# A change to a kernel

A Trainium2 kernel in Tile. Each change is traced through the code before it is run; then its result is given, and at the end why.

## The inputs

From the reference program:

~~~python
D_MODEL = 1024
BATCH = 1
SEQ = 1024
DEPTH = 1
MEM_LEN = 256
DIFF_HEADS = 8
DIFF_HEAD_DIM = 64
DIFF_WIDTH = DIFF_HEADS * 2 * DIFF_HEAD_DIM
Q_BLOCK = 128
RET_HEADS = 4
RET_KEY_DIM = 128
RET_VAL_DIM = 256
RET_QK_WIDTH = RET_HEADS * RET_KEY_DIM
RET_WIDTH = RET_HEADS * RET_VAL_DIM
RET_CHUNK = 128
LRU_WIDTH = D_MODEL
LRU_BLOCKS = 8
LRU_BLOCK_W = LRU_WIDTH // LRU_BLOCKS
CONV_WIDTH = 4
LRU_C = 8.0
N_BRANCH = 3
XA_HEADS = 4
XA_HEAD_DIM = 128
XA_WIDTH = XA_HEADS * XA_HEAD_DIM
D_FF = 4 * D_MODEL
IN_WIDTHS = (DIFF_WIDTH, DIFF_WIDTH, DIFF_WIDTH, RET_QK_WIDTH, RET_QK_WIDTH, RET_WIDTH, RET_WIDTH, LRU_WIDTH, LRU_WIDTH, N_BRANCH * D_MODEL)
IN_COLS = 3 * DIFF_WIDTH + 2 * RET_QK_WIDTH + 2 * RET_WIDTH + 2 * LRU_WIDTH + N_BRANCH * D_MODEL
kernel_name = 'hybrid_diffattn_retention_rglru_gated'
~~~

The reference program's inputs, by name, type and shape:

~~~text
x: float32 [1, 1024, 1024]
mem: float32 [1, 256, 1024]
norm_mix: float32 [1, 1024]
w_in: float32 [1, 1024, 11264]
diff_lq1: float32 [1, 64]
diff_lk1: float32 [1, 64]
diff_lq2: float32 [1, 64]
diff_lk2: float32 [1, 64]
diff_subln: float32 [1, 128]
lru_conv_w: float32 [1, 4, 1, 1024]
lru_conv_b: float32 [1, 1024]
lru_wa: float32 [1, 8, 128, 128]
lru_ba: float32 [1, 1024]
lru_wx: float32 [1, 8, 128, 128]
lru_bx: float32 [1, 1024]
lru_lambda: float32 [1, 1024]
w_branch: float32 [1, 3, 1024, 1024]
w_out: float32 [1, 1024, 1024]
norm_xattn: float32 [1, 1024]
norm_mem: float32 [1, 1024]
xa_wq: float32 [1, 1024, 512]
xa_wkv: float32 [1, 1024, 1024]
xa_wo: float32 [1, 512, 1024]
norm_mlp: float32 [1, 1024]
mlp_w1: float32 [1, 1024, 4096]
mlp_w2: float32 [1, 4096, 1024]
norm_final: float32 [1024]
~~~

## The kernel

This version passes the check below. Parts that the changes do not touch are left out, as marked.

~~~python
import math
from contextlib import ExitStack
import numpy as np
import concourse.bass as bass
import concourse.tile as tile
from concourse import mybir
F32 = mybir.dt.float32
F32R = mybir.dt.float32r
AF = mybir.ActivationFunctionType
ALU = mybir.AluOpType
AX = mybir.AxisListType
PSUM = bass.MemoryType.PSUM
DRAM = bass.MemoryType.DRAM
P = 128
S = 1024
D = 1024
KT = 8
HB = 512
MEM = 256
# ... lines 20 to 26 left out
NV = V_LAM + 8
def f32(ap):
    return ap.bitcast(F32)
class Split:
    def __init__(self, hi, lo):
        self.hi, self.lo = hi, lo
    def __getitem__(self, key):
        return Split(self.hi[key], self.lo[key])
# ... lines 35 to 41 stand in the diff
        nc.tensor.matmul(ps, lhsT=lhs.hi, rhs=rhs.lo, start=False, stop=False)
        nc.tensor.matmul(ps, lhsT=lhs.lo, rhs=rhs.hi, start=False, stop=stop)
    def mmk(self, ps, pairs):
        n = len(pairs)
        for i, (l, r) in enumerate(pairs):
            self.mm3(ps, l, r, i == 0, i == n - 1)
    def split(self, dst, src, lo_engine=None):
        ins = self.nc.scalar.copy(dst.hi, src)
        (lo_engine or self.nc.vector).tensor_tensor(dst.lo, src, f32(dst.hi), op=ALU.subtract)
        return ins
    def after(self, key, ins):
        prev = self.last.get(key)
        if prev is not None:
            self.tc.add_manual_dep(
# ... lines 56 to 88 stand in the diff
        return g
    def setup(self):
        nc, tc, a, ctx = self.nc, self.tc, self.a, self.ctx
        self.const = ctx.enter_context(tc.tile_pool(name="const", bufs=1))
        self.small = ctx.enter_context(tc.tile_pool(name="small", bufs=4))
        self.stage = ctx.enter_context(tc.tile_pool(name="stage", bufs=3))
        self.wpool = ctx.enter_context(tc.tile_pool(name="wpool", bufs=4))
        self.dram = ctx.enter_context(tc.tile_pool(name="dram", bufs=1, space=DRAM))
        self.ps = ctx.enter_context(tc.tile_pool(name="ps", bufs=2, space=PSUM))
# ... lines 98 to 103 stand in the diff
        self.ident, self.ones, self.tril, self.negm = (cm[:, i, :] for i in range(4))
        self.mhalf = self.const.tile([P, 8], F32, name="mhalf")
        nc.gpsimd.memset(self.mhalf, -0.5)
        self.vec = self.const.tile([P, NV], F32, name="vec")
        self.eps5 = self.const.tile([P, 1], F32, name="eps5")
# ... lines 109 to 117 stand in the diff
        nc.vector.tensor_reduce(l2, pr, axis=AX.X, op=ALU.add)
        nc.scalar.activation(l2, l2, AF.Exp)
        lam = sm.tile([1, 1], F32, name="lam")
        nc.vector.tensor_tensor(lam, l2[:, 0:1], l2[:, 1:2], op=ALU.subtract)
        nc.vector.tensor_scalar(lam, lam, -1.0, -(0.8 - 0.6), op0=ALU.mult, op1=ALU.add)
        lp = self.ps.tile([P, HB], F32, tag="mm", name="lp")
        nc.tensor.matmul(lp[:, 0:1], lhsT=self.ones[0:1, :], rhs=lam, start=True, stop=True)
        self.nlam = sm.tile([P, 1], F32, name="nlam")
        nc.vector.tensor_copy(self.nlam, lp[:, 0:1])
        self.sub8 = sm.tile([P, 1], F32, name="sub8")
        nc.vector.tensor_scalar(self.sub8, self.vec[:, V_SUB:V_SUB + 1], 1.0 - (0.8 - 0.6), None, op0=ALU.mult)
        lam8 = self.vec[:, V_LAM:V_LAM + 8]
        t = [sm.tile([P, 8], F32, name=f"sp{i}") for i in range(4)]
        nl, z, u, sr = t
        nc.vector.tensor_scalar(nl, lam8, -1.0, None, op0=ALU.mult)
        nc.vector.tensor_tensor(z, lam8, nl, op=ALU.max)
        nc.scalar.activation(z, z, AF.Exp, scale=-1.0)
        nc.vector.tensor_scalar(u, z, 2.0, None, op0=ALU.add)
        nc.vector.reciprocal(u, u)
        nc.vector.tensor_tensor(z, z, u, op=ALU.mult)
        nc.vector.tensor_tensor(u, z, z, op=ALU.mult)
        nterm = 9
        nc.vector.tensor_scalar(sr, u, 1.0 / (2 * nterm + 1), 1.0 / (2 * nterm - 1), op0=ALU.mult, op1=ALU.add)
        for k in range(nterm - 2, -1, -1):
            nc.vector.tensor_tensor(sr, sr, u, op=ALU.mult)
            nc.vector.tensor_scalar(sr, sr, 1.0 / (2 * k + 1), None, op0=ALU.add)
        nc.vector.tensor_tensor(sr, sr, z, op=ALU.mult)
        nc.vector.tensor_scalar(sr, sr, 2.0, None, op0=ALU.mult)
        nc.vector.tensor_scalar(nl, nl, 0.0, None, op0=ALU.max)
        nc.vector.tensor_tensor(sr, sr, nl, op=ALU.add)
        self.sp4 = sm.tile([P, 8], F32, name="sp4")
        self.spm8 = sm.tile([P, 8], F32, name="spm8")
        nc.vector.tensor_scalar(self.sp4, sr, 4.0, None, op0=ALU.mult)
# ... lines 151 to 172 stand in the diff
        ps = self.ps.tile([P, 2, 256], F32, tag="mm", name="psg")
        for j in range(2):
            self.mmk(ps[:, j, :], [(self.hs(2 * pr + j, kt), self.wg[kt // 4][:, kt % 4, :]) for kt in range(KT)])
        self.nc.scalar.activation(self.sg[h][:, 2 * pr:2 * pr + 2, :], ps, AF.Silu)
    def ret_proj(self, h, n, c):
# ... lines 178 to 180 left out
        ps = self.ps.tile([P, HB], F32, tag="mm", name="psq")
# ... lines 182 to 184 left out
        for j in range(2):
            w = self.rdec[:, n, h, j:j + 1]
            src = ps[:, j * P:(j + 1) * P]
# ... lines 188 to 194 left out
        ks = rp.tile([P, 2, P], F32R, tag="ks", name="ks", bufs=3)
# ... lines 196 to 198 left out
    def ret_trans(self, h, n, c):
        tp = self.rps.tile([P, 2, P], F32, tag="tp", name="tpr", bufs=2)
# ... lines 201 to 217 left out
            kv = self.rps.tile([P, 256], F32, tag="kv", name="kv")
# ... lines 219 to 228 left out
    def ret_out(self, h, n, c):
# ... lines 230 to 236 left out
        rs = self.small.tile([P, 1], F32, tag="rsr", name="rsr")
# ... lines 238 to 240 left out
        nc.vector.tensor_scalar(on, on, rs, None, op0=ALU.mult)
# ... lines 242 to 244 left out
        tpo = self.rps.tile([P, 2, P], F32, tag="tp", name="tpo", bufs=2)
# ... lines 246 to 253 left out
    def retention(self):
        self.ret_consts()
        stages = [self.ret_proj, self.ret_trans, self.ret_state, self.ret_out, self.ret_store]
        cs = [(h, n, {}) for h in range(4) for n in range(8)]
        for t in range(len(cs) + len(stages) - 1):
            if t < len(cs) and cs[t][1] == 0:
                for pr in range(4):
                    self.ret_gate(cs[t][0], pr)
            for k, f in enumerate(stages):
                if 0 <= t - k < len(cs):
# ... lines 264 to 269 stand in the diff
        self.sin = rp.tile([P, 8, P], F32, name="sin")
        self.rdec = rp.tile([P, 8, 4, 2], F32, name="rdec")
        nc.scalar.dma_start(self.rdec, a["rdec"])
# ... lines 273 to 279 stand in the diff
        vs = [Split(v[:, 0], v[:, 1]) for v in vs]
        self.vd[2 * pr], self.vd[2 * pr + 1] = vs
        for sp in range(4):
            ps = self.ps.tile([P, 2, 2, P], F32, tag="mm", name="psv")
            for j in range(2):
                self.mmk(ps[:, j].rearrange("p a b -> p (a b)"),
                         [(self.hs(2 * sp + j, kt), wv[kt // 4][:, kt % 4, :]) for kt in range(KT)])
# ... lines 287 to 294 left out
        for half in range(2):
            ps = self.ps.tile([P, HB], F32, tag="mm", name="psk")
# ... lines 297 to 302 left out
        for half in range(2):
            ps = self.ps.tile([P, HB], F32, tag="mm", name="psk")
# ... lines 305 to 317 left out
            sc = aps.tile([P, 2 * HB], F32, tag="sc", name="sc", bufs=2)
# ... lines 319 to 322 left out
            mx = self.small.tile([P, 1], F32, tag="mx", name="mx")
# ... lines 324 to 349 left out
            self.oTd = self.aps.tile([P, HB], F32, tag="oT", name="oT")
# ... lines 351 to 362 left out
        oT = self.oTd
# ... lines 364 to 367 left out
        nc.scalar.activation(sq, ms, AF.Ln, bias=self.eps5, scale=1.0 / P)
        nc.scalar.activation(sq, sq, AF.Exp, scale=-0.5)
        od = ap.tile([P, HB], F32, tag="od", name="od", bufs=2)
        nc.vector.scalar_tensor_tensor(od, oT, self.sub8, sq, op0=ALU.mult, op1=ALU.mult)
# ... lines 372 to 374 left out
        for _ in self.diff_v(0):
            pass
        for _ in self.diff_qk(0):
# ... lines 378 to 406 left out
        st = lp.tile([P, KT, P], F32, tag="lst", name="lst", bufs=1)
# ... lines 408 to 412 left out
    def lru(self, n, lp, lps):
        nc, a, vec = self.nc, self.a, self.vec
        col = lambda base, t=0: vec[:, base + 8 * t + n:base + 8 * t + n + 1]
        w = self.weight(a["w_lru"][n, 0], 8)
        lx = lp.tile([P, S + 3], F32, tag="lx", name="lx")
        nc.gpsimd.memset(lx[:, 0:3], 0.0)
        for half in range(2):
            ps = self.ps.tile([P, HB], F32, tag="mm", name="psl")
# ... lines 421 to 426 left out
        xs = lp.tile([P, 2, S], F32R, tag="xcs", name="xcs")
        xs = Split(xs[:, 0, :], xs[:, 1, :])
# ... lines 429 to 431 left out
        for half in range(2):
            ps = self.ps.tile([P, HB], F32, tag="mm", name="psl")
# ... lines 434 to 437 left out
        for dst, lw, vb in ((r, self.lwa, V_BA), (g, self.lwx, V_BX)):
            for half in range(2):
                sl = slice(half * HB, (half + 1) * HB)
# ... lines 441 to 444 left out
        nc.scalar.activation(t, r, AF.Tanh, scale=self.sp4[:, n:n + 1])
        nc.scalar.activation(r, r, AF.Exp, scale=self.spm8[:, n:n + 1])
# ... lines 447 to 453 left out
    def gates(self, count, pool, tag):
        nc = self.nc
        for _ in range(count):
            i = self.gate_order[self.n_gates]
            self.n_gates += 1
            w = self.weight(self.a["w_gate"][i], 8)
            for half in range(2):
                ps = self.ps.tile([P, HB], F32, tag="mm", name="psg")
                self.proj_T(w, half, ps)
                s = pool.tile([P, HB], F32, tag=tag, name="gs", bufs=2)
# ... lines 464 to 474 stand in the diff
                self.after("wdma", self.nc.sync.dma_start(st, src[kt * P:(kt + 1) * P, :]))
                self.after("wsplit", self.split(oT[kt], st, self.nc.gpsimd if kt % 2 else self.nc.vector))
                yield
        return oT, load()
    def branch(self, order, i, oT, bw, bps, nxt, first=0, mT=None):
        nc, a = self.nc, self.a
        for n in range(8):
            rows = slice(n * P, (n + 1) * P)
            grow = slice((i * 8 + n) * P, (i * 8 + n + 1) * P)
            wb = self.weight(a["w_br"][i * 8 + n], 8)
            for half in range(2):
                sl = slice(half * HB, (half + 1) * HB)
# ... lines 487 to 489 left out
                if order > 0:
                    pv = bw.tile([P, HB], F32, tag="pv", name="pv", bufs=3)
                    nc.sync.dma_start(pv, (self.acc0, self.acc1)[order - 1][rows, sl])
                ps = bps.tile([P, HB], F32, tag="b", name="psb", bufs=3)
                self.mmk(ps, [(wb[:, kt, :], oT[kt][:, sl]) for kt in range(KT)])
                y = bw.tile([P, HB], F32, tag="y", name="y", bufs=3)
                nc.vector.tensor_tensor(y, ps, sg, op=ALU.mult)
                if order > 0:
                    nc.vector.tensor_tensor(y, y, pv, op=ALU.add)
# ... lines 499 to 542 stand in the diff
            self.mmk(ps[:, 0:MEM], [(w[:, kt, :], hm[:, kt, :]) for kt in range(KT)])
            self.split(self.xK[:, h, :], ps[:, 0:MEM])
        w = [self.weight(a["w_xv"][u], 2) for u in range(4)]
        for m in range(2):
            ps = self.ps.tile([P, HB], F32, tag="mm", name="psxv")
            self.mmk(ps, [(hm[:, kt, m * P:(m + 1) * P], w[kt // 2][:, kt % 2, :]) for kt in range(KT)])
            self.split(self.xV[:, m, :], ps)
# ... lines 550 to 685 stand in the diff
                for st, _ in enumerate(self.norm_x(work, nps)):
                    if st == 1:
# ... lines 688 to 729 stand in the diff
    c = np.ascontiguousarray
    def units(w, kts):
        k, n = w.shape
        return c(w.reshape(k // (P * kts), kts, P, n).transpose(0, 2, 1, 3)).reshape(k // (P * kts), P, kts * n)
    def cols(w, width, kts):
        k, n = w.shape
# ... lines 736 to 741 left out
    dq, dk, dv, rq, rk, rv, rg, lx, ly, gt = (w[:, o[i]:o[i + 1]] for i in range(10))
    eo = lambda t: t.reshape(D, 4, 64, 2).transpose(0, 1, 3, 2).reshape(D, 4, P)
    ret = np.concatenate([eo(rq), eo(rk), rv.reshape(D, 4, 256)], axis=2).reshape(D, 4 * 512)
    col = lambda v: v.reshape(-1, P).T
    vec = np.concatenate([col(diff_subln[0]), col(lru_conv_w[0]), col(lru_conv_b[0]), col(lru_ba[0]), col(lru_bx[0]),
# ... lines 747 to 750 left out
    cs, sn = np.cos(phase), np.sin(phase)
# ... lines 752 to 787 left out
~~~

## The check

Each version is built for the chip and then run in the instruction-level simulator with its race detector on. The run must end, and the outputs must be finite and agree with the reference within bounds. A version can fail by a data race, a semaphore race, a deadlock, NaN or inf, wrong values, a read of memory that it has not written, or a refusal by the build. The simulator fills memory that was never written with NaN and refuses most reads of bytes that still belong to an earlier tile. Tile gives a tile its slot at its first write; tiles of one tag take their slots in the order in which the code first writes them, while other ready work may be reordered; a deadlock over slots is found when the kernel is built. The race detector takes semaphore waits and drains, with what follows from them, as order. Queue order serves between TensorE's matmuls and transposes, except in the row-tile case below; on another engine it does not order a compute instruction's write after an earlier compute instruction's read, whatever the distance. It also counts as data races, when nothing orders them, two engines on one PSUM bank and 32-partition quadrant, reads included; two matmuls from different row tiles of one tiling mode into one bank and quadrant; and two Pool instructions in which different Q7 cores both read or both write the same 16 partitions, the cores being counted from each operand's start partition. A wait on an engine's compute instruction covers its earlier compute instructions. Most reads of SBUF or PSUM bytes last written under another tensor's name are refused, padding included.

## Change 1, to the kernel above

~~~diff
--- before.py
+++ after.py
@@ -35,7 +35,7 @@
 class Kernel:
     def __init__(self, tc, a, out, ctx):
         self.tc, self.nc, self.a, self.out, self.ctx = tc, tc.nc, a, out, ctx
-        self.last = {}
+        self.last, self.put_off = {}, []
     def mm3(self, ps, lhs, rhs, start, stop):
         nc = self.nc
         nc.tensor.matmul(ps, lhsT=lhs.hi, rhs=rhs.hi, start=start, stop=False)
@@ -56,33 +56,41 @@
                 ins.ins, prev.ins.name, mybir.DependencyInfo(mybir.DependencyClass.NoSync, mybir.DependencyReason.DATA),
                 reason="program order")
         self.last[key] = ins
-    def weight(self, unit, kts, pool=None, tag="w", wbufs=2, dst=None):
+    def weight(self, unit, kts, pool=None, tag="w", wbufs=2, dst=None, lo=None):
         st = self.stage.tile([P, D], F32, tag="st", name="st")
         self.after("wdma", self.nc.sync.dma_start(st, unit))
         w = dst
         if dst is None:
             w = (pool or self.wpool).tile([P, 2, D], F32R, tag=tag, name=tag, bufs=None if pool is None else wbufs)
         s = Split(w[:, 0, :], w[:, 1, :])
-        self.after("wsplit", self.split(s, st, self.nc.gpsimd))
+        self.after("wsplit", self.split(s, st, lo or self.nc.gpsimd))
         return Split(*[p.rearrange("p (k c) -> p k c", k=kts) for p in (s.hi, s.lo)])
     def rstd(self, dst, src, scale, eps):
-        g = self.nc.gpsimd
-        g.tensor_scalar(dst, src, scale, eps, op0=ALU.mult, op1=ALU.add)
-        g.tensor_tensor(dst, dst, self.mhalf[:, : dst.shape[-1]], op=ALU.pow)
-    def norm_T(self, xt, gain, dst, work, psum, tag):
+        self.nc.vector.tensor_scalar(dst, src, scale, eps, op0=ALU.mult, op1=ALU.add)
+        self.nc.gpsimd.tensor_tensor(dst, dst, self.mhalf[:, : dst.shape[-1]], op=ALU.pow)
+    def norm_rows(self, xt, gain, work, bufs=2):
         nc = self.nc
-        xs = work.tile([P, D], F32, tag="xs", name="xs")
+        xs = work.tile([P, D], F32, tag="xs", name="xs", bufs=bufs)
         ss = self.small.tile([P, 1], F32, tag="ss", name="ss", bufs=4)
         nc.scalar.activation(xs, xt, AF.Square, accum_out=ss)
         rs = self.small.tile([P, 1], F32, tag="rs", name="rs", bufs=4)
         self.rstd(rs, ss, 1.0 / D, 1e-6)
         nc.vector.scalar_tensor_tensor(xs, xt, rs, gain, op0=ALU.mult, op1=ALU.mult)
+        return xs
+    def rows_T(self, xs, dst, psum):
         for q in range(2):
-            tp = psum.tile([P, 4, P], F32, tag=tag, name="tp", bufs=2)
+            tp = psum.tile([P, 4, P], F32, tag="tp", name="tp", bufs=2)
             for k in range(4):
                 kt = 4 * q + k
-                nc.tensor.transpose(tp[:, k, :], xs[:, kt * P:(kt + 1) * P], self.ident)
-            self.split(dst[:, 4 * q:4 * q + 4, :], tp)
+                self.nc.tensor.transpose(tp[:, k, :], xs[:, kt * P:(kt + 1) * P], self.ident)
+            self.split(dst[q], tp)
+    def later(self, f=None, depth=1):
+        if f is not None:
+            self.put_off.append(f)
+        while len(self.put_off) > (depth if f is not None else max(0, len(self.put_off) - 1)):
+            self.put_off.pop(0)()
+            if f is None:
+                break
     def gain(self, pool, row):
         g = pool.tile([P, D], F32, tag="gain", name="gain")
         self.nc.sync.dma_start(g, self.a["gains"][row:row + 1, :].partition_broadcast(P))
@@ -98,6 +106,7 @@
         dr = lambda n, shape: self.dram.tile(shape, F32, name=n)
         self.orT, self.odT, self.olT = dr("orT", [D, S]), dr("odT", [D, S]), dr("olT", [D, S])
         self.acc0, self.acc1, self.gsp = dr("acc0", [D, S]), dr("acc1", [D, S]), dr("gsp", [3 * D, S])
+        self.h1 = self.dram.tile([8, 7, P, 2, HB], F32, name="h1")
         self.x2, self.x3 = dr("x2", [S, D]), dr("x3", [S, D])
         cm = self.const.tile([P, 4, P], F32, name="cm")
         nc.scalar.dma_start(cm, a["cmat"])
@@ -109,9 +118,9 @@
         nc.gpsimd.memset(self.eps5, 1e-5)
     def scalars(self):
         nc, a, sm = self.nc, self.a, self.const
-        nc.scalar.dma_start(self.vec, a["vec"])
+        self.after("wdma", nc.sync.dma_start(self.vec, a["vec"]))
         lq = sm.tile([1, 4, 64], F32, name="lq")
-        nc.scalar.dma_start(lq, a["dlam"])
+        self.after("wdma", nc.sync.dma_start(lq, a["dlam"]))
         pr = sm.tile([1, 2, 64], F32, name="pr")
         nc.vector.tensor_tensor(pr, lq[:, 0::2, :], lq[:, 1::2, :], op=ALU.mult)
         l2 = sm.tile([1, 2], F32, name="l2")
@@ -151,22 +160,22 @@
         nc.vector.tensor_scalar(self.spm8, sr, -8.0, None, op0=ALU.mult)
     def norm_x(self, work, psum):
         nc = self.nc
-        g = self.gain(work, 0)
         self.hT = []
         for half in range(2):
-            t = self.slotA.tile([P, 2, KT, HB], F32R, tag="sA", name="hT")
-            self.hT.append(Split(t[:, 0], t[:, 1]))
+            self.hT.append([self.block(self.slotA) for _ in range(2)])
         for st in range(8):
             xt = work.tile([P, D], F32, tag="xt", name="xt", bufs=6)
-            nc.sync.dma_start(xt, self.a["x"][st * P:(st + 1) * P, :])
+            self.after("wdma", nc.sync.dma_start(xt, self.a["x"][st * P:(st + 1) * P, :]))
+            if st == 0:
+                g = self.gain(work, 0)
             c = (st % 4) * P
-            self.norm_T(xt, g, self.hT[st // 4][:, :, c:c + P], work, psum, "tp")
+            self.rows_T(self.norm_rows(xt, g, work, 3), [b[:, :, c:c + P] for b in self.hT[st // 4]], psum)
             yield
     def hs(self, st, kt):
         c = (st % 4) * P
-        return self.hT[st // 4][:, kt, c:c + P]
+        return self.hT[st // 4][kt // 4][:, kt % 4, c:c + P]
     def ret_gate_weights(self, h):
-        self.wg = [self.weight(self.a["w_rg"][h, u], 4) for u in range(2)]
+        self.wg = [self.weight(self.a["w_rg"][h, u], 4, lo=self.nc.vector if h == 0 else None) for u in range(2)]
     def ret_gate(self, h, pr):
         if pr == 0:
             self.sg[h] = self.rp.tile([P, 8, 256], F32, tag="sg", name="sg", bufs=2)
@@ -264,6 +273,8 @@
                     f(*cs[t - k])
             if t < len(cs) and cs[t][1] == 1 and cs[t][0] < 3:
                 self.ret_gate_weights(cs[t][0] + 1)
+            if t == 12:
+                self.scalars()
     def ret_consts(self):
         nc, rp, a = self.nc, self.rp, self.a
         self.cos = rp.tile([P, 8, P], F32, name="cos")
@@ -273,7 +284,7 @@
         nc.scalar.dma_start(self.cos, a["cos"])
         nc.scalar.dma_start(self.sin, a["sin"])
     def proj_T(self, w, half, ps):
-        self.mmk(ps, [(w[:, kt, :], self.hT[half][:, kt, :]) for kt in range(KT)])
+        self.mmk(ps, [(w[:, kt, :], self.hT[half][kt // 4][:, kt % 4, :]) for kt in range(KT)])
     def diff_v(self, pr):
         wv = [self.weight(self.a["w_dv"][pr, u], 4) for u in range(2)]
         vs = [self.ap.tile([P, 2, 8, P], F32R, tag="v", name="vd", bufs=3) for _ in range(2)]
@@ -464,11 +475,11 @@
                 nc.vector.tensor_copy(s, ps)
                 nc.sync.dma_start(self.gsp[i * P:(i + 1) * P, half * HB:(half + 1) * HB], s)
                 yield
-    def load_oT(self, src, slots, tag):
+    def load_oT(self, src, slots):
         oT = []
-        for q in range(2):
-            t = slots.tile([P, 4, 2, S], F32R, tag=tag, name="oTs")
-            oT += [Split(t[:, k, 0, :], t[:, k, 1, :]) for k in range(4)]
+        for q in range(4):
+            t = slots.tile([P, 2, 2, S], F32R, tag="s", name="oTs")
+            oT += [Split(t[:, k, 0, :], t[:, k, 1, :]) for k in range(2)]
         def load():
             for kt in range(KT):
                 st = self.stage.tile([P, D], F32, tag="st", name="sto")
@@ -499,44 +510,45 @@
                 if order < 2:
                     nc.sync.dma_start((self.acc0, self.acc1)[order][rows, sl], y)
                 else:
-                    self.split(mT[half][:, n, :], y)
+                    self.split(mT[half][n // 4][:, n % 4, :], y)
             if n >= first and nxt is not None:
                 for _ in range(2):
                     next(nxt, None)
     def w_out(self, half, mT, w, hx, work, psum, g):
         nc, a = self.nc, self.a
-        xts = []
-        for cb in range(2):
-            for j in range(4):
-                st = 4 * half + j
-                if cb == 0:
-                    xt = work.tile([P, D], F32, tag="xt", name="xt2", bufs=4)
-                    nc.sync.dma_start(xt, a["x"][st * P:(st + 1) * P, :])
-                    xts.append(xt)
+        for j in range(4):
+            rows = slice((4 * half + j) * P, (4 * half + j + 1) * P)
+            xt = work.tile([P, D], F32, tag="xt", name="xt2", bufs=2)
+            nc.sync.dma_start(xt, a["x"][rows, :])
+            for cb in range(2):
                 ps = self.ps.tile([P, HB], F32, tag="mm", name="pso")
-                self.mmk(ps, [(mT[half][:, kt, j * P:(j + 1) * P], w[cb][kt // 2][:, kt % 2, :]) for kt in range(KT)])
+                self.mmk(ps, [(mT[half][kt // 4][:, kt % 4, j * P:(j + 1) * P], w[cb][kt // 2][:, kt % 2, :]) for kt in range(KT)])
                 sl = slice(cb * HB, (cb + 1) * HB)
-                nc.vector.tensor_tensor(xts[j][:, sl], xts[j][:, sl], ps, op=ALU.add)
-                if cb == 1:
-                    nc.sync.dma_start(self.x2[st * P:(st + 1) * P, :], xts[j])
-                    self.norm_T(xts[j], g, hx[:, :, j * P:(j + 1) * P], work, psum, "tp")
-    def slot(self, pool, tag):
-        return pool.tile([P, 2, KT, HB], F32R, tag=tag, name="slot")
-    def mem_path(self, work, psum):
-        nc, a = self.nc, self.a
-        kv = self.slotB.tile([P, 4, 2, D], F32R, tag="sB", name="kvox")
+                nc.vector.tensor_tensor(xt[:, sl], xt[:, sl], ps, op=ALU.add)
+            nc.sync.dma_start(self.x2[rows, :], xt)
+            xs = self.norm_rows(xt, g, work)
+            self.later(lambda xs=xs, j=j: self.rows_T(xs, [b[:, :, j * P:(j + 1) * P] for b in hx], psum))
+    def block(self, pool):
+        t = pool.tile([P, 2, 4, HB], F32R, tag="s", name="block")
+        return Split(t[:, 0], t[:, 1])
+    def mem_slot(self):
+        kv, hm = (self.slotB.tile([P, 2, 2, D], F32R, tag="s", name="kvox") for _ in range(2))
         K, V = kv[:, 0].rearrange("p t (h m) -> p t h m", m=MEM), kv[:, 1].rearrange("p t (m e) -> p t m e", e=HB)
         self.xK, self.xV = Split(K[:, 0], K[:, 1]), Split(V[:, 0], V[:, 1])
-        self.ox = [Split(kv[:, 2 + t // 2, t % 2].rearrange("p (c e) -> p c e", e=HB), None) for t in range(4)]
-        hi, lo = kv[:, 2], kv[:, 3]
-        hm = Split(hi.rearrange("p a (k m) -> p (a k) m", m=MEM), lo.rearrange("p a (k m) -> p (a k) m", m=MEM))
-        ov = Split(hi.rearrange("p a (k m) -> p (a k) m", m=HB), lo.rearrange("p a (k m) -> p (a k) m", m=HB))
-        self.ox = ov
+        view = lambda t, m: t.rearrange("p a (k m) -> p (a k) m", m=m)
+        self.hm, ox = (Split(view(hm[:, 0], m), view(hm[:, 1], m)) for m in (MEM, HB))
+        self.ox = [ox]
+    def mem_norm(self, work):
         g = self.gain(work, 2)
+        self.mxs = []
         for m in range(2):
-            xt = work.tile([P, D], F32, tag="xt", name="xtm", bufs=4)
-            nc.sync.dma_start(xt, a["mem"][m * P:(m + 1) * P, :])
-            self.norm_T(xt, g, hm[:, :, m * P:(m + 1) * P], work, psum, "tp")
+            xt = work.tile([P, D], F32, tag="xt", name="xtm", bufs=2)
+            self.nc.sync.dma_start(xt, self.a["mem"][m * P:(m + 1) * P, :])
+            self.mxs.append(self.norm_rows(xt, g, work))
+    def mem_path(self, psum):
+        nc, a, hm = self.nc, self.a, self.hm
+        for m in range(2):
+            self.rows_T(self.mxs[m], [hm[:, 4 * q:4 * q + 4, m * P:(m + 1) * P] for q in range(2)], psum)
         for h in range(4):
             w = self.weight(a["w_xk"][h], 8)
             ps = self.ps.tile([P, HB], F32, tag="mm", name="psxk")
@@ -550,136 +562,327 @@
     def xa_q(self, half, h, c):
         w = self.weight(self.a["w_xq"][h], 8)
         ps = self.ps.tile([P, HB], F32, tag="mm", name="psxq")
-        self.mmk(ps, [(w[:, kt, :], self.hx[half][:, kt, :]) for kt in range(KT)])
-        u = (4 * half + h) % 3
+        self.mmk(ps, [(w[:, kt, :], self.hx[half][kt // 4][:, kt % 4, :]) for kt in range(KT)])
+        u = h
         c["q"] = Split(self.xt_q[:, u, 0, :], self.xt_q[:, u, 1, :])
         self.split(c["q"], ps)
-    def xa_scores(self, half, h, c):
+    def xa_scores(self, half, h, c, sp):
         nc = self.nc
         scale = 128.0 ** -0.5
-        c["p"] = []
-        for sp in range(2):
-            sc = self.xps.tile([P, 2, MEM], F32, tag="sc", name="scx", bufs=2)
-            for j in range(2):
-                s = (2 * sp + j) * P
-                self.mm3(sc[:, j, :], c["q"][:, s:s + P], self.xK[:, h, :], True, True)
-            mx = self.small.tile([P, 2], F32, tag="mxx", name="mxx")
-            nc.vector.tensor_reduce(mx, sc, axis=AX.X, op=ALU.max, negate=True)
-            nc.vector.tensor_scalar(mx, mx, scale, None, op0=ALU.mult)
-            p = self.xw.tile([P, 2, MEM], F32, tag="px", name="px", bufs=3)
-            l = self.small.tile([P, 2], F32, tag="lx", name="lxs")
-            for j in range(2):
-                nc.scalar.activation(p[:, j, :], sc[:, j, :], AF.Exp, bias=mx[:, j:j + 1], scale=scale, accum_out=l[:, j:j + 1])
-            nc.vector.reciprocal(l, l)
-            for j in range(2):
-                nc.vector.tensor_scalar(p[:, j, :], p[:, j, :], l[:, j:j + 1], None, op0=ALU.mult)
-            c["p"].append(p)
-    def xa_trans(self, half, h, c):
+        sc = self.xps.tile([P, 2, MEM], F32, tag="sc", name="scx", bufs=2)
+        for j in range(2):
+            s = (2 * sp + j) * P
+            self.mm3(sc[:, j, :], c["q"][:, s:s + P], self.xK[:, h, :], True, True)
+        mx = self.small.tile([P, 2], F32, tag="mxx", name="mxx")
+        nc.vector.tensor_reduce(mx, sc, axis=AX.X, op=ALU.max, negate=True)
+        nc.vector.tensor_scalar(mx, mx, scale, None, op0=ALU.mult)
+        if sp == 0:
+            c["p"] = self.xw.tile([P, 4, MEM], F32, tag="ts", name="px", bufs=2)
+        p = c["p"][:, 2 * sp:2 * sp + 2, :]
+        l = self.small.tile([P, 2], F32, tag="lx", name="lxs")
+        for j in range(2):
+            nc.scalar.activation(p[:, j, :], sc[:, j, :], AF.Exp, bias=mx[:, j:j + 1], scale=scale, accum_out=l[:, j:j + 1])
+        nc.vector.reciprocal(l, l)
+        for j in range(2):
+            nc.vector.tensor_scalar(p[:, j, :], p[:, j, :], l[:, j:j + 1], None, op0=ALU.mult)
+    def xa_trans(self, half, h, c, sp):
         u = h % 2
         c["pT"] = Split(self.xt_p[:, u, 0], self.xt_p[:, u, 1])
-        for sp in range(2):
-            tp = self.xps.tile([P, 2, 2, P], F32, tag="tp", name="tpx")
-            for m in range(2):
-                for j in range(2):
-                    self.nc.tensor.transpose(tp[:, m, j, :], c["p"][sp][:, j, m * P:(m + 1) * P], self.ident)
-            self.split(c["pT"][:, :, sp * 256:(sp + 1) * 256], tp.rearrange("p m j c -> p m (j c)"))
+        tp = self.xps.tile([P, 2, 2, P], F32, tag="tp", name="tpx")
+        for m in range(2):
+            for j in range(2):
+                self.nc.tensor.transpose(tp[:, m, j, :], c["p"][:, 2 * sp + j, m * P:(m + 1) * P], self.ident)
+        self.split(c["pT"][:, :, sp * 256:(sp + 1) * 256], tp.rearrange("p m j c -> p m (j c)"))
     def xa_av(self, half, h, c):
         av = self.xps.tile([P, HB], F32, tag="av", name="av", bufs=1)
         self.mmk(av, [(self.xV[:, m, h * P:(h + 1) * P], c["pT"][:, m, :]) for m in range(2)])
-        self.split(self.ox[:, h, :], av)
-    def xa_out(self, half, hf, work, g):
-        nc, a = self.nc, self.a
-        w = [[self.weight(a["w_xo"][cb, u], 2) for u in range(2)] for cb in range(2)]
-        for j in range(4):
-            st = 4 * half + j
-            xt = work.tile([P, D], F32, tag="xt", name="xt3", bufs=4)
-            nc.sync.dma_start(xt, self.x2[st * P:(st + 1) * P, :])
-            for cb in range(2):
-                ps = self.ps.tile([P, HB], F32, tag="mm", name="psxo")
-                self.mmk(ps, [(self.ox[:, kt, j * P:(j + 1) * P], w[cb][kt // 2][:, kt % 2, :]) for kt in range(4)])
-                sl = slice(cb * HB, (cb + 1) * HB)
-                nc.vector.tensor_tensor(xt[:, sl], xt[:, sl], ps, op=ALU.add)
+        self.split(self.ox[half][:, h, :], av)
+    def xa_out(self, st, cb, g):
+        nc, half, j = self.nc, st // 4, st % 4
+        if cb == 0:
+            self.xts[st] = self.xw.tile([P, D], F32, tag="xt", name="xt3", bufs=2)
+            nc.sync.dma_start(self.xts[st], self.x2[st * P:(st + 1) * P, :])
+        xt = self.xts[st]
+        ps = self.ps.tile([P, HB], F32, tag="mm", name="psxo")
+        self.mmk(ps, [(self.ox[half][:, kt, j * P:(j + 1) * P], self.wo[cb][kt // 2][:, kt % 2, :]) for kt in range(4)])
+        sl = slice(cb * HB, (cb + 1) * HB)
+        nc.vector.tensor_tensor(xt[:, sl], xt[:, sl], ps, op=ALU.add)
+        if cb == 1:
             nc.sync.dma_start(self.x3[st * P:(st + 1) * P, :], xt)
-            self.norm_T(xt, g, hf[:, :, j * P:(j + 1) * P], work, self.xps, "tp")
-            yield
+            xs = self.norm_rows(xt, g, self.xw)
+            self.later(lambda: self.mlp_rows(xs, st), 9)
+    def mlp_rows(self, xs, st):
+        nc, v, hf = self.nc, self.nc.vector, self.hf
+        col = slice(st // 2 * P, (st // 2 + 1) * P)
+        b = {k: t[:, :, col] for k, t in hf.items()}
+        tps = [self.tps() for _ in range(2)]
+        for q, tp in enumerate(tps):
+            for k in range(4):
+                kt = 4 * q + k
+                nc.tensor.transpose(tp[:, k, :], xs[:, kt * P:(kt + 1) * P], self.ident)
+        if st % 2 == 0:
+            self.split(b["B11"], tps[0])
+            self.split(b["B21"], tps[1])
+            return
+        t12, t22 = tps
+        T = [self.xw.tile([P, 2, 4, P], F32, tag="ts", name="mt", bufs=2) for _ in range(2)]
+        T = [T[i // 2][:, i % 2] for i in range(4)]
+        sub = lambda o, x, y, eng=v: eng.tensor_tensor(o, x, y, op=ALU.subtract)
+        self.split(b["B22"], t22)
+        nc.scalar.copy(T[2], t12)
+        sub(T[2], t22, T[2])
+        sub(T[0], t12, f32(b["B11"].hi))
+        sub(T[0], T[0], f32(b["B11"].lo))
+        sub(T[1], t22, T[0])
+        for i in (2, 0, 1):
+            self.split(b[f"T{i + 1}"], T[i], nc.gpsimd)
+        if st > 4:
+            sub(T[3], f32(b["B21"].hi), T[1], nc.gpsimd)
+            nc.gpsimd.tensor_tensor(T[3], T[3], f32(b["B21"].lo), op=ALU.add)
+            self.split(b["T4"], T[3], nc.gpsimd)
+    def mlp_t4(self, i):
+        g, col = self.nc.gpsimd, slice(i * P, (i + 1) * P)
+        b = {k: t[:, :, col] for k, t in self.hf.items()}
+        t = self.xw.tile([P, 2, 4, P], F32, tag="ts", name="mt4", bufs=2)
+        for x, p in ((0, "hi"), (1, "lo")):
+            g.tensor_tensor(t[:, x], f32(getattr(b["B21"], p)), f32(getattr(b["T2"], p)), op=ALU.subtract)
+        g.tensor_tensor(t[:, 0], t[:, 0], t[:, 1], op=ALU.add)
+        self.split(b["T4"], t[:, 0], g)
     def xattn(self, hx, work, psum):
         self.hx, self.xw, self.xps = hx, work, psum
-        tmp = self.slotA.tile([P, 8, D], F32R, tag="sA", name="xtmp")
-        self.xt_q = tmp[:, 0:3].rearrange("p u (t c) -> p u t c", t=2)
-        self.xt_p = tmp[:, 4:8].rearrange("p (u t) (m c) -> p u t m c", u=2, m=2)
+        q, pT = (self.slotA.tile([P, 4, D], F32R, tag="s", name="xtmp") for _ in range(2))
+        self.xt_q = q.rearrange("p u (t c) -> p u t c", t=2)
+        self.xt_p = pT.rearrange("p (u t) (m c) -> p u t m c", u=2, m=2)
+        cs = [(half, h, {}) for half in range(2) for h in range(4)]
+        Q, AV = (lambda u, f=f: f(*cs[u]) for f in (self.xa_q, self.xa_av))
+        def SC(u):
+            for sp in range(2):
+                if u < 8:
+                    self.xa_scores(*cs[u], sp)
+                if u > 0:
+                    self.xa_trans(*cs[u - 1], sp)
+        Q(0)
+        self.later()
+        Q(1)
+        Q(2)
+        self.mem_path(psum)
         g = self.gain(work, 3)
-        stages = [self.xa_q, self.xa_scores, self.xa_trans, self.xa_av]
-        cs = [(half, h, {}) for half in range(2) for h in range(4)]
-        hf, out = [], None
-        for t in range(len(cs) + len(stages) - 1):
-            for k, f in enumerate(stages):
-                if 0 <= t - k < len(cs):
-                    half, h, _ = cs[t - k]
-                    if f == self.xa_av and half == 1 and h == 0:
-                        for _ in out:
-                            pass
-                    f(*cs[t - k])
-                    if f == self.xa_av and h == 3:
-                        s = self.slot(*((self.slotB, "sB") if half == 0 else (self.slotA, "sA")))
-                        hf.append(Split(s[:, 0], s[:, 1]))
-                        out = self.xa_out(half, hf[-1], work, g)
-                        for _ in out:
-                            pass
-            if out is not None:
-                next(out, None)
-        for _ in out:
-            pass
-        return hf
-    def mlp1(self, fs, hf, h1, mw):
+        SC(0)
+        Q(3)
+        for u in range(1, 6):
+            SC(u)
+            if u < 5:
+                Q(u + 3)
+            if u > 1:
+                AV(u - 2)
+        self.wo = [[self.weight(self.a["w_xo"][cb, u], 2) for u in range(2)] for cb in range(2)]
+        self.ox.append(self.block(self.slotB))
+        self.hf = {"B11": self.block(self.slotB)}
+        self.hf.update({k: self.block(self.slotA) for k in ("B21", "B22", "T1", "T2")})
+        self.hf["T3"] = self.block(self.slotB)
+        self.tps = lambda: psum.tile([P, 4, P], F32, tag="tp", name="tpm")
+        self.xts = {}
+        for i in range(4):
+            for cb in range(2):
+                self.xa_out(i, cb, g)
+            if i > 0:
+                self.later()
+            if i < 3:
+                SC(i + 6)
+            AV(i + 4)
+        return g
+    def xa_last(self, g):
+        self.tps = lambda: self.mps.tile([P, 4, P], F32, tag="p", name="tpm", bufs=6)
+        self.hf["T4"] = self.block(self.slotB)
+        for st in range(4, 8):
+            for cb in range(2):
+                self.xa_out(st, cb, g)
+            self.later()
+    LEFT = {1: "A11", 2: "A12", 3: "S4", 4: "A22", 5: "S1", 6: "S2", 7: "S3"}
+    RIGHT = {1: "B11", 2: "B21", 3: "B22", 4: "T4", 5: "T1", 6: "T2", 7: "T3"}
+    ORDER = (1, 2, 6, 7, 5, 4, 3)
+    H1 = ("B11", "T3", "B21", "B22", "T1", "T2", "T4")
+    def left(self, raw, s1, s2, s4, eng):
+        tt = lambda o, x, y, op: eng.tensor_tensor(o, x, y, op=op)
+        tt(s1, raw["A21"], raw["A22"], ALU.add)
+        tt(raw["A21"], raw["A11"], raw["A21"], ALU.subtract)
+        tt(s2, s1, raw["A11"], ALU.subtract)
+        tt(s4, raw["A12"], s2, ALU.subtract)
+        raw.update(S1=s1, S2=s2, S4=s4, S3=raw["A21"])
+    def w1_raw(self, p):
+        raw = {}
+        for i in range(2):
+            st = self.stage.tile([P, D], F32, tag="st", name="st")
+            self.after("wdma", self.nc.sync.dma_start(st, self.a["w_1"][2 * p + i]))
+            for j in range(2):
+                raw[f"A{i + 1}{j + 1}"] = st[:, j * HB:(j + 1) * HB]
+        self.left(raw, *(self.sraw[:, 3 * (p % 2) + i, :] for i in range(3)), self.nc.vector)
+        return raw
+    def w1_unit(self, src, lo):
+        if self.n_units % 2 == 0:
+            self.utile = self.wpool.tile([P, 2, 2, HB], F32R, tag="w", name="wu")
+        t = self.utile[:, self.n_units % 2]
+        self.n_units += 1
+        u = Split(t[:, 0], t[:, 1])
+        self.after("wsplit", self.split(u, src, lo))
+        return Split(*[x.rearrange("p (k c) -> p k c", k=4) for x in (u.hi, u.lo)])
+    def mlp1(self, p, k, c):
+        nc, v, hf = self.nc, self.nc.vector, self.hf
+        if k == 1:
+            c["w"] = self.w1_raw(p)
+        u = self.w1_unit(c["w"][self.LEFT[k]], v if p < 2 else nc.gpsimd)
+        r = hf[self.RIGHT[k]]
+        ps = self.mps.tile([P, HB], F32, tag="p", name="ps1", bufs=6)
+        self.mmk(ps, [(u[:, kt, :], r[:, kt, :]) for kt in range(4)])
+        c[k] = ps
+        tt = lambda o, x, y, op=ALU.add: v.tensor_tensor(o, x, y, op=op)
+        def ready(name, *needs):
+            ok = name not in c and all(n in c for n in needs)
+            if ok:
+                c[name] = True
+            return ok
+        def tile(name, tag):
+            if name not in c:
+                c[name] = self.xw.tile([P, 2, HB], F32, tag=tag, name=name, bufs=2)
+            return c[name]
+        def out(o, x):
+            tt(o, x, c["t"][:, 1 if any(x is c.get(i) for i in (4, 5)) else 0])
+            v.scalar_tensor_tensor(o, o, 0.0, o, op0=ALU.max, op1=ALU.mult)
+        if ready("u1", 1):
+            nc.scalar.copy(tile("t", "xs")[:, 0], c[1])
+        if ready("c11", 2, "u1"):
+            out(tile("ha", "xt")[:, 0], c[2])
+        if ready("u2", 6, "c11"):
+            tt(c["t"][:, 0], c[6], c["t"][:, 0])
+        if ready("u3", 7, "u2"):
+            tt(c["t"][:, 1], c[7], c["t"][:, 0])
+        if ready("c22", 5, "u3"):
+            out(tile("hb", "ts")[:, 1], c[5])
+            tt(c["t"][:, 0], c[5], c["t"][:, 0])
+        if ready("c21", 4, "u3"):
+            out(tile("hb", "ts")[:, 0], c[4])
+        if ready("c12", 3, "c22"):
+            out(c["ha"][:, 1], c[3])
+        if ready("end", "c11", "c21", "c22", "c12"):
+            a, b = c["ha"], c["hb"]
+            t, t4 = self.xw.tile([P, 2, HB], F32, tag="ts", name="ht", bufs=2), self.sraw[:, 6 + p % 2, :]
+            tt(t[:, 0], a[:, 1], a[:, 0], ALU.subtract)
+            tt(a[:, 1], b[:, 1], a[:, 1], ALU.subtract)
+            tt(t[:, 1], b[:, 1], t[:, 0], ALU.subtract)
+            tt(t4, b[:, 0], t[:, 1], ALU.subtract)
+            dst = self.h1[p // 2][:, :, p % 2, :]
+            for i, x in enumerate((a, b, t)):
+                nc.sync.dma_start(dst[2 * i:2 * i + 2].rearrange("u p c -> p u c"), x)
+            nc.sync.dma_start(dst[6], t4)
+    def w2_raw(self, c):
+        t = self.slotB.tile([P, 4, D], F32, tag="s", name="w2")
+        self.after("wdma", self.nc.sync.dma_start(t, self.a["w_2"][4 * c:4 * c + 4].rearrange("f p d -> p f d")))
+        raw = {f"A{i + 1}{j + 1}": t[:, j::2, i * HB:(i + 1) * HB] for i in range(2) for j in range(2)}
+        self.left(raw, *(self.xw.tile([P, 2, HB], F32, tag=t, name="s2", bufs=2) for t in ("xt", "xt", "ts")), self.nc.gpsimd)
+        return raw
+    def w2_unit(self, src, lo):
+        t = self.wpool.tile([P, 2, 2, HB], F32R, tag="w", name="wu")
+        u = Split(t[:, 0], t[:, 1])
+        self.after("wsplit", self.split(u, src, lo))
+        return u
+    def h1_unit(self, c, name):
+        if self.n_units % 2 == 0:
+            self.utile = self.slotB.tile([P, 2, 2, 2, HB], F32R, tag="s", name="hu")
+        t = self.utile[:, self.n_units % 2]
+        self.n_units += 1
+        st = self.stage.tile([P, 2, HB], F32, tag="st", name="sth")
+        self.after("wdma", self.nc.sync.dma_start(st, self.h1[c, self.H1.index(name)]))
+        u = Split(t[:, 0], t[:, 1])
+        self.split(u, st)
+        return u
+    def mlp2(self, c, acc, mps, gf):
+        nc, v, g = self.nc, self.nc.vector, self.nc.gpsimd
+        first, last = c == 0, c == 7
+        def add(k, x, st, eng=v):
+            eng.tensor_tensor(acc[k][:, st, :], acc[k][:, st, :], x if isinstance(x, bass.AP) else acc[x][:, st, :], op=ALU.add)
+        raw = self.w2_raw(c)
+        if last:
+            for st in range(4):
+                add(3, 5, st, g)
+        for k in (1, 2, 4, 5, 7, 6, 3) if first else (1, 6, 7, 2, 4, 5, 3):
+            w, h = self.w2_unit(raw[self.LEFT[k]], v if last and k in (7, 4, 5, 3) else g), self.h1_unit(c, self.RIGHT[k])
+            if first and k in (2, 4, 5):
+                x3 = self.x3.rearrange("(t s p) c -> s p t c", s=2, p=P)
+                for i, s, d in {2: ((2, 0, 0),), 4: ((4, 0, 1),), 5: ((5, 1, 1), (3, 1, 0))}[k]:
+                    nc.sync.dma_start(acc[i], x3[s][:, :, d * HB:(d + 1) * HB])
+                if k == 5:
+                    v.tensor_tensor(acc[3], acc[3], acc[5], op=ALU.subtract)
+            for st in range(4):
+                ps = mps.tile([P, HB], F32, tag="m2", name="ps2")
+                self.mmk(ps, [(h[:, r, st * P:(st + 1) * P], w[:, r, :]) for r in range(2)])
+                if first and k in (1, 6, 7):
+                    nc.scalar.copy(acc[k][:, st, :], ps)
+                else:
+                    add(k, ps, st)
+                if not last:
+                    continue
+                if k == 1:
+                    add(6, 1, st)
+                    add(2, 1, st, g)
+                elif k == 6:
+                    add(7, 6, st)
+                    add(3, 6, st, g)
+                elif k == 7:
+                    add(4, 7, st)
+                    add(5, 7, st, g)
+                elif k == 5:
+                    add(3, ps, st)
+                self.out_rows(st, k, acc[k][:, st, :], gf)
+    def out_rows(self, st, k, x, gf):
         nc = self.nc
-        w = {f: self.weight(self.a["w_1"][f], 8) for f in fs}
-        for f in fs:
-            self.h1[f] = h1[f % 4]
-        order = [(f, half) for half in range(2) for f in fs] if fs[0] == 0 else [(f, half) for f in fs for half in range(2)]
-        for f, half in order:
-            sl = slice(half * HB, (half + 1) * HB)
-            ps = self.ps.tile([P, HB], F32, tag="mm", name="ps1")
-            self.mmk(ps, [(w[f][:, kt, :], hf[half][:, kt, :]) for kt in range(KT)])
-            r = mw.tile([P, HB], F32, tag="rl", name="rl", bufs=2)
-            nc.scalar.activation(r, ps, AF.Relu)
-            nc.vector.tensor_tensor(r, r, r, op=ALU.mult)
-            self.split(self.h1[f][:, sl], r, nc.gpsimd)
-    def mlp(self, hf, mw, mps):
-        nc, a = self.nc, self.a
-        NB, NF = 2, 32
-        t = self.slotA.tile([P, 8, D], F32, tag="sA", name="acc")
-        acc = [t[:, st, :] for st in range(8)]
-        t = self.slotB.tile([P, 4, 2, D], F32R, tag="sB", name="h1")
-        h1 = [Split(t[:, f, 0, :], t[:, f, 1, :]) for f in range(4)]
-        for st in range(8):
-            nc.sync.dma_start(acc[st], self.x3[st * P:(st + 1) * P, :])
-        gf = self.gain(mw, 4)
-        self.h1 = {}
-        self.mlp1(range(0, NB), hf, h1, mw)
-        for b in range(NF // NB):
-            if (b + 1) * NB < NF:
-                self.mlp1(range((b + 1) * NB, (b + 2) * NB), hf, h1, mw)
-            fs = range(b * NB, (b + 1) * NB)
-            w2 = {f: self.weight(a["w_2"][f], 1) for f in fs}
-            for st in range(8):
-                for cb in range(2):
-                    sl = slice(cb * HB, (cb + 1) * HB)
-                    ps = mps.tile([P, HB], F32, tag="m2", name="ps2")
-                    self.mmk(ps, [(self.h1[f][:, st * P:(st + 1) * P], w2[f][:, 0, sl]) for f in fs])
-                    nc.vector.tensor_tensor(acc[st][:, sl], acc[st][:, sl], ps, op=ALU.add)
-                if (b + 1) * NB == NF:
-                    xs = mw.tile([P, D], F32, tag="xs", name="xsf", bufs=2)
-                    ss = self.small.tile([P, 1], F32, tag="ss", name="ssf", bufs=4)
-                    nc.scalar.activation(xs, acc[st], AF.Square, accum_out=ss)
-                    rs = self.small.tile([P, 1], F32, tag="rs", name="rsf", bufs=4)
-                    self.rstd(rs, ss, 1.0 / D, 1e-6)
-                    nc.vector.scalar_tensor_tensor(xs, acc[st], rs, gf, op0=ALU.mult, op1=ALU.mult)
-                    nc.sync.dma_start(self.out[st * P:(st + 1) * P, :], xs)
+        if k in (2, 5):
+            o = (k == 5) * HB
+            xs = self.xw.tile([P, D], F32, tag=("ts", "xs")[st % 2], name="xsf", bufs=2)
+            ss = self.small.tile([P, 2], F32, tag="ssf", name="ssf", bufs=8)
+            nc.scalar.activation(xs[:, o:o + HB], x, AF.Square, accum_out=ss[:, 0:1])
+            nc.gpsimd.tensor_tensor(xs[:, o:o + HB], x, gf[:, o:o + HB], op=ALU.mult)
+            self.rows[k, st] = (xs, ss, o)
+        elif k in (4, 3):
+            xs, ss, o = self.rows[{4: 2, 3: 5}[k], st]
+            row = (2 * st + (k == 3)) * P
+            n = HB - o
+            nc.scalar.activation(xs[:, n:n + HB], x, AF.Square, accum_out=ss[:, 1:2])
+            rs = self.small.tile([P, 1], F32, tag="rs", name="rsf", bufs=4)
+            nc.gpsimd.tensor_tensor(rs, ss[:, 0:1], ss[:, 1:2], op=ALU.add)
+            self.rstd(rs, rs, 1.0 / D, 1e-6)
+            nc.scalar.activation(xs[:, o:o + HB], xs[:, o:o + HB], AF.Copy, scale=rs)
+            nc.sync.dma_start(self.out[row:row + P, o:o + HB], xs[:, o:o + HB])
+            nc.vector.scalar_tensor_tensor(xs[:, n:n + HB], x, rs, gf[:, n:n + HB], op0=ALU.mult, op1=ALU.mult)
+            nc.sync.dma_start(self.out[row:row + P, n:n + HB], xs[:, n:n + HB])
+    def mlp_in(self):
+        self.n_units = 0
+        self.sraw = self.slotB.tile([P, 8, HB], F32, tag="s", name="sraw")
+        cs = [{}, {}]
+        for p, k in [(p, k) for k in (1, 2, 3, 7, 6) for p in range(2)] + [(0, 5), (0, 4), (1, 5), (1, 4)]:
+            self.mlp1(p, k, cs[p])
+            if k == 1 and p == 1:
+                self.later()
+            if k == 7:
+                self.mlp_t4(p)
+        for p in range(2, 16):
+            c = {}
+            for k in self.ORDER:
+                self.mlp1(p, k, c)
+    def mlp_out(self, mps):
+        nc = self.nc
+        self.n_units, self.rows, acc = 0, {}, {}
+        for ks in ((1, 2), (4, 5), (7, 6), (3,)):
+            t = self.slotA.tile([P, 2, 4, HB], F32, tag="s", name="acc")
+            for i, k in enumerate(ks):
+                acc[k] = t[:, i]
+        gf = self.gain(self.xw, 4)
+        for c in range(8):
+            self.mlp2(c, acc, mps, gf)
     def run(self):
         tc, nc, a = self.tc, self.nc, self.a
         pool = lambda name, bufs=1, side="right", **kw: tc.tile_pool(name=name, bufs=bufs, side=side, reuse_waits="tile", **kw)
         self.setup()
-        with pool("slotA", bufs=2, side="left") as self.slotA:
+        with pool("slotA", bufs=4, side="left") as self.slotA:
             self.sg = {}
             self.n_gates, self.gate_order = 0, [b * 8 + n for b in (1, 0, 2) for n in range(8)]
             with pool("nx") as work, pool("nps", space=PSUM) as nps:
@@ -688,42 +891,43 @@
                         self.ret_gate_weights(0)
             with pool("ret") as self.rp, pool("rps", space=PSUM) as self.rps:
                 self.retention()
-            self.scalars()
             with pool("att") as self.ap, pool("aps", space=PSUM) as self.aps:
                 self.attention()
             with pool("lru", bufs=2) as lp, pool("lps", bufs=4, space=PSUM) as lps:
                 self.lwa, self.lwx = (self.lru_weights(a[k], lp, k) for k in ("w_la", "w_lx"))
                 for n in range(8):
                     self.lru(n, lp, lps)
-            with pool("slotB", bufs=2) as self.slotB:
+            with pool("slotB", bufs=4) as self.slotB:
                 with pool("bw") as bw, pool("bps", space=PSUM) as bps:
                     rest = self.gates(24 - self.n_gates, bw, "gs")
-                    oT1, load = self.load_oT(self.orT, self.slotB, "sB")
+                    oT1, load = self.load_oT(self.orT, self.slotB)
                     for k, _ in enumerate(rest):
                         if k >= 8:
                             next(load, None)
-                    oT0, load = self.load_oT(self.odT, self.slotA, "sA")
+                    oT0, load = self.load_oT(self.odT, self.slotA)
                     self.branch(0, 1, oT1, bw, bps, load)
-                    oT2, load = self.load_oT(self.olT, self.slotB, "sB")
+                    oT2, load = self.load_oT(self.olT, self.slotB)
                     self.branch(1, 0, oT0, bw, bps, load)
-                    mT = [Split(t[:, 0], t[:, 1]) for t in (self.slot(self.slotA, "sA"), self.slot(self.slotA, "sA"))]
+                    mT = [[self.block(self.slotA) for _ in range(2)] for _ in range(2)]
                     self.branch(2, 2, oT2, bw, bps, None, 0, mT)
                 with pool("work") as work:
                     with pool("xps", bufs=2, space=PSUM) as xps:
                         g = self.gain(work, 1)
-                        s = self.slot(self.slotB, "sB")
-                        hx = [Split(s[:, 0], s[:, 1])]
+                        hx = [[self.block(self.slotB) for _ in range(2)]]
                         w = [[self.weight(a["w_o"][0, u], 2) for u in range(4)]]
-                        wx = self.slotB.tile([P, 4, 2, D], F32R, tag="sB", name="wx")
-                        w.append([self.weight(a["w_o"][1, u], 2, dst=wx[:, u]) for u in range(4)])
+                        wx = [self.slotB.tile([P, 2, 2, D], F32R, tag="s", name="wx") for _ in range(2)]
+                        w.append([self.weight(a["w_o"][1, u], 2, dst=wx[u // 2][:, u % 2]) for u in range(4)])
                         self.w_out(0, mT, w, hx[0], work, xps, g)
-                        s = self.slot(self.slotA, "sA")
-                        hx.append(Split(s[:, 0], s[:, 1]))
+                        hx.append([self.block(self.slotA) for _ in range(2)])
                         self.w_out(1, mT, w, hx[1], work, xps, g)
-                        self.mem_path(work, xps)
-                        hf = self.xattn(hx, work, xps)
-                with pool("mw") as mw, pool("mps", bufs=4, space=PSUM) as mps:
-                    self.mlp(hf, mw, mps)
+                        self.mem_slot()
+                        self.mem_norm(work)
+                        g = self.xattn(hx, work, xps)
+                    with pool("mps", space=PSUM) as self.mps:
+                        self.xa_last(g)
+                        self.mlp_in()
+                    with pool("m2ps", bufs=6, space=PSUM) as m2ps:
+                        self.mlp_out(m2ps)
 def host_arrays(x, mem, norm_mix, w_in, diff_lq1, diff_lk1, diff_lq2, diff_lk2, diff_subln, lru_conv_w, lru_conv_b,
                 lru_wa, lru_ba, lru_wx, lru_bx, lru_lambda, w_branch, w_out, norm_xattn, norm_mem, xa_wq, xa_wkv, xa_wo,
                 norm_mlp, mlp_w1, mlp_w2, norm_final):
~~~

### Trace

1. The diff in order.
 - `put_off` list and `later`.
 - `weight` gets `lo`.
 - `rstd` is split between Vector and Pool.
 - `norm_T` becomes `norm_rows` and `rows_T`.
 - DRAM tile `h1` is added.
 - `vec` and `dlam` loads move to sync, and `scalars()` moves to t == 12 of the retention.
 - hT, mT, hx and oT become 16 KiB blocks of tag "s". slotA and slotB go from 2 to 4 slots.
 - The memory path is split into `mem_slot`, `mem_norm` and `mem_path`, and cross-attention is interleaved with its output.
 - mlp1 and mlp2 become seven-product block multiplies over `hf`, `h1`, `sraw`, `acc`.
 - PSUM pools mps (6) and m2ps (6) take the place of mps (4).

2. Sizes. `block` is 2·4·512·4 = 16384 bytes. `[P,2,2,D]`, `[P,4,D]` and `[P,2,2,2,HB]` are also 16384. Both slot pools stay at 64 KiB. The work stage holds slots 128, wpool 32, stage 12, and xt, xs, ts at 8 each plus gain 4: 200 KiB. Before, work was xt 16, xs 4, px 6, gain 4 = 30 KiB, now 28. The only growth in `small` is `ssf` with 8 buffers. Space does not grow at this peak. PSUM: mm 2 with tp 2, sc 2, av 1 is 7 banks; mm 2 with 6 is 8. Closed.

3. Deferred transposes. In `w_out` depth 1 leaves one entry after eight appends; the `later()` after `Q(0)` pops it, before `Q(4)` reads hx[1]. Is xs (2 buffers) deadlocked in `mem_norm`? Live are the pending xs and two mxs. The second mxs waits for the pending transposes, which depend on psum tp and hx[1] only, not on mxs. They can go ahead. Closed.

4. slotA order: mT (4), hx1 (2), q, pT, then B21, B22, T1, T2, then acc (4). hx1 takes mT[0]'s slots, since half 0 is done. B21 and B22 take hx1's after `Q(7)`. T1 takes q's after `SC(7)`. T2 needs pT, whose last reader is `AV(7)`.

5. slotB order: wx (2), hx0 (2), hm, kv, ox1, B11, T3, T4, sraw. ox1 and B11 take hx0's slots. T3 is first written in row 1, at i = 2, while kv, ox0, ox1 and B11 are live. Can ox0 be freed? Its last readers are the matmuls of `xa_out(3, *)`, which need two "mm" banks, released by the adds of `xa_out(2)`, and the wo weights. They do not depend on T3.

6. Is there a cycle over "ts" (2 buffers)? Row 1 runs before `SC(8)`, which reads px7. Written first is `nc.scalar.copy(T[2], t12)`, in px6's slot. `sub(T[0], t12, ...)` needs another slot: px7 is held by transposes that need a tp bank, and both tp banks are t12 and t22, held until T[0] and T[1] are computed. That arc is circular. The other slot breaks it: T[2]'s tile is free after `self.split(b["T3"], T[2], nc.gpsimd)`, because T[3] is only used for st > 4, and T3 gets ox0's slot by step 5. T[0] then takes that slot, t12 and t22 are read, the transposes of unit 7 run, `AV(7)` runs, and pT frees T2. It depends on ready PE work passing blocked transposes. Open only in that sense.

7. `xa_last`. Rows 3 to 6 are popped after xa_out 4 to 7. T4 takes the remaining one of kv and ox0; sraw takes ox1's slot after xa_out(7). Row 7 is popped after `mlp1(1, 1, ...)`. The third "xs" tile there (`t` of p = 1) waits for xs7's transposes, which wait only for "p" banks: ps, ps, tpm, tpm fit in 6. k = 1 reads B11 and k = 2 reads B21, both filled by even rows 0, 2, 4, 6. k = 3 comes after row 7. T4 columns 2 and 3 come from rows 5 and 7, columns 0 and 1 from `mlp_t4(0)` and `mlp_t4(1)`, before k = 4. All written before read.

8. Stage has 3 buffers, and p = 0 and p = 1 together want 4. The fourth load waits for the A11/A12 tile of p = 0. Its readers are the subtractions in `left` and units k = 1 and 2; in the wsplit chain only p = 1's k = 1 stands between, and it reads the third tile. Its unit does not need A21. No cycle.

9. PSUM "p" in `mlp_in`: held before k = 5 are c3 ×2, c7 ×2, and c6 of each p: at most 6. u2 and u3 of p = 0 need its c6 and c7, both present. Fits. In "ts", hb0 and ht0, then hb1 after hb0's DMA. Closed.

10. Algebra. S1 = A21+A22, S2 = S1−A11, S3 = A11−A21, S4 = A12−S2; T1 = B12−B11, T2 = B22−T1, T3 = B22−B12, T4 = B21−T2. Then C11 = P1+P2, C12 = P1+P6+P5+P3, C21 = P1+P6+P7+P4, C22 = P1+P6+P7+P5. `out` picks t[:,1] for c4 and c5 and t[:,0] for c2 and c3, which at c12 holds P1+P6+P5. Right. The stores give H1 order: (c11, T3), (c21, c22), (T1, T2), T4; T1 is taken before a[:,1] is overwritten.

11. `mlp2`. `t[:, j::2, ...]` gives f = 4c+j and 4c+j+2, and h1[c][:, :, p%2] holds units 2p+i: same features. acc[2], [4], [5], [3] start from x3 at (even, low), (even, high), (odd, high), (odd, low) minus acc[5]. At c = 7 acc[3] gains acc[5] before acc[7] enters, then `add(3, ps, st)` for the last P5: the x3 parts cancel rightly. k = 1, 6, 7 chain before 2, 4, 5, 3. Output rows 2·st and 2·st+1 match token parity.

12. Operand rules. Pool reads T, raw, acc and h only in SBUF; the new PSUM reads are on Scalar or Vector, one PSUM input each, as the Trainium skill's PSUM page requires. `rstd`'s scaling moved to Vector. Four transposes in one bank accumulate nothing, which that page allows.

13. Last "ts" use. At c = 7 S4 holds one ts slot until k = 3's split; xsf of st 0 takes the other; st 2 waits for st 0's stores after k = 4, or for S4's split. Neither depends on st 2's tile. hu and w2 share four slots: at most w2(c), a straddling hu, w2(c+1) and one more. No cycle.

14. Early `scalars()`: vec and lam are loaded before attention and the LRU use them. It writes const tiles only, and the psum "mm" tile is released by the copy to nlam.

15. Weighing. No wrong index or unwritten read was found. The riskiest new access is T[0] in row 1: the "ts", tp and slotB waits close only through `self.split(b["T3"], T[2], nc.gpsimd)` with ox0 freed by xa_out(3). The forecast is a pass, with a deadlock as the main alternative.

Verdict before the run: it passes the check (chance of passing: 72 in 100).

### Result

The version passed the check.

## Why change 1 passed

A near version read memory that it had not written, or went out of bounds:

~~~text
RuntimeError: Attempt to read data for sbuf tensor block_15044 (id: 1790) accessed memory that's potentially conflicting with
  - block_13558 (line 533, 
~~~

From that version to this one (the hunks that bear on the fault; 6 others are left out):

~~~diff
--- before.py
+++ after.py
@@ -696,10 +695,8 @@
         self.tps = lambda: self.mps.tile([P, 4, P], F32, tag="p", name="tpm", bufs=6)
         self.hf["T4"] = self.block(self.slotB)
-        for i, (st, cb) in enumerate(((4, 0), (4, 1), (5, 0), (5, 1), (6, 0), (7, 0), (6, 1), (7, 1))):
-            self.xa_out(st, cb, g)
-            if i in (1, 3, 5):
-                self.later()
-            if i in (2, 4):
-                self.mlp_t4(i // 2 - 1)
+        for st in range(4, 8):
+            for cb in range(2):
+                self.xa_out(st, cb, g)
+            self.later()
     LEFT = {1: "A11", 2: "A12", 3: "S4", 4: "A22", 5: "S1", 6: "S2", 7: "S3"}
     RIGHT = {1: "B11", 2: "B21", 3: "B22", 4: "T4", 5: "T1", 6: "T2", 7: "T3"}
@@ -864,5 +861,8 @@
         for p, k in [(p, k) for k in (1, 2, 3, 7, 6) for p in range(2)] + [(0, 5), (0, 4), (1, 5), (1, 4)]:
             self.mlp1(p, k, cs[p])
-            self.later()
+            if k == 1 and p == 1:
+                self.later()
+            if k == 7:
+                self.mlp_t4(p)
         for p in range(2, 16):
             c = {}
~~~

The easiest place to break is the deferred `mlp_rows`. `mlp1` with k = 1 multiplies by `hf["B11"]`, all four 128-column parts, and rows 0, 2, 4 and 6 fill those through `self.split(b["B11"], tps[0])`. The traced order of calls must put row 6 before that read. Tile orders a read after writes already traced; it cannot wait for one traced later. This follows from the code and the check.

On entering `xa_last`, rows 0, 1 and 2 are popped and row 3 is pending. Here each of the four `st` trips ends in `self.later()`, which pops rows 3, 4, 5 and 6. Only row 7 stays. It is odd and only reads B11 and B21, without writing them, and it is popped after `mlp1(1, 1, ...)`, before k = 2.

The near version called `later()` only at `if i in (1, 3, 5)`, popping rows 3, 4 and 5. Its `mlp_in` popped row 6 only after `self.mlp1(p, k, cs[p])` had already run for p = 0, k = 1. That product read column part 3 of B11 before any write. The message, a read of one `block` tile over bytes of another `block` tile, fits: B11 in a slot likely last held by an `hx[0]` block. The message does not name the variables.

On a chip. No chip run of this version is shown, and a pass in the simulator leaves that open.

The trace in hindsight. The forecast was right. Step 7 decided it: "Rows 3 to 6 are popped after xa_out 4 to 7", with B11 filled by rows 0, 2, 4 and 6. The recount agrees: three pops before `xa_last`, four in it, one after `mlp1(1, 1, ...)`, eight rows in all. Step 15 ranked the slot waits of row 1 as the riskiest, while the near run broke at the pop count that step 7 had closed. The result settles step 6's open point: the build found an order in which `T[0]` gets its "ts" slot. That step leaned on the scheduler letting ready work pass blocked transposes, which the check's text allows.

To carry over. When work is put off in a queue of closures, count the pops up to each reader and check that every part of the tile it reads has its writer traced before it; Tile orders only what is traced earlier.
